# A change to a kernel

A Trainium2 kernel in Tile. Each change is traced through the code before it is run; then its result is given, and at the end why.

## The inputs

From the reference program:

~~~python
D_MODEL = 1024
BATCH = 1
SEQ = 256
DEPTH = 1
N_MEM = 256
EPS = 1e-6
FOX_HEADS = 8
FOX_HEAD_DIM = 64
FOX_WIDTH = FOX_HEADS * FOX_HEAD_DIM
Q_BLOCK = 128
GDN_HEADS = 4
GDN_HEAD_DIM = 128
GDN_WIDTH = GDN_HEADS * GDN_HEAD_DIM
CONV_WIDTH = 4
CHUNK = 64
MIX_WIDTH = FOX_WIDTH + GDN_WIDTH
IN_PROJ_SIZES = (FOX_WIDTH, FOX_WIDTH, FOX_WIDTH, FOX_HEADS,
                 GDN_WIDTH, GDN_WIDTH, GDN_WIDTH, GDN_WIDTH, GDN_HEADS, GDN_HEADS)
IN_PROJ_WIDTH = sum(IN_PROJ_SIZES)
SPLIT_POINTS = tuple(np.cumsum(IN_PROJ_SIZES)[:-1].tolist())
MEM_HEADS = 4
MEM_HEAD_DIM = D_MODEL // MEM_HEADS
D_FF = 2816
FFN_RESIDUAL_WEIGHT = 0.5
CONV_WIDTH_2 = D_MODEL
CONV_TAPS = 31
DIFF_HEADS = 8
DIFF_HEAD_DIM = 64
DIFF_V_DIM = 2 * DIFF_HEAD_DIM
QK_WIDTH = DIFF_HEADS * 2 * DIFF_HEAD_DIM
ATTN_WIDTH = DIFF_HEADS * DIFF_V_DIM
ROPE_THETA = 500000.0
ROPE_DIM = DIFF_HEAD_DIM // 4
IN_SIZES = (CONV_WIDTH_2, CONV_WIDTH_2, QK_WIDTH, QK_WIDTH, ATTN_WIDTH, D_MODEL, D_MODEL)
def setup_inputs(seed=0):
    out = dict(first_inputs(seed))
    for name, value in second_inputs(seed + 1).items():
        if name != "x":
            out[name + "_2"] = value
    return out
def setup_inputs(seed=0):
    import zlib
    import numpy as np
    out = dict(_drawn_inputs(seed))
    spreads = {}
    factors = {'ffn1_post_norm': 3.338,
     'gdn_out_norm': 3.304,
     'mix_post_norm': 2.901,
     'mem_pre_norm': 3.858,
     'mem_kv_norm': 2.733,
     'mem_post_norm': 3.343,
     'ffn2_pre_norm': 4.346,
     'ffn2_post_norm': 6.842,
     'norm1_g_2': 6.874,
     'conv_dw_b_2': 64.0,
     'conv_ln_g_2': 43.695,
     'conv_ln_b_2': 64.0,
     'b_pw2_2': 64.0,
     'q_norm_g_2': 8.0,
     'k_norm_g_2': 8.0,
     'lambda_q1_2': 64.0,
     'lambda_k1_2': 64.0,
     'lambda_q2_2': 8.0,
     'lambda_k2_2': 8.0,
     'subln_g_2': 39.775,
     'norm2_g_2': 6.784,
     'router_bias_2': 8.0}
    for name, (base, spread) in spreads.items():
        noise = np.random.default_rng([zlib.crc32(name.encode()), seed]).standard_normal(out[name].shape)
        drawn = base * np.exp(spread * noise) if base else spread * noise
        out[name] = __import__('jax').numpy.asarray(drawn.astype(out[name].dtype))
    for name, factor in factors.items():
        out[name] = (out[name] * factor).astype(out[name].dtype)
    return out
~~~

## The kernel

This version passes the check below. Parts that the changes do not touch are left out, as marked.

~~~python
import math
from contextlib import ExitStack
import concourse.bass as bass
from concourse import mybir
dt = mybir.dt
F32, F32R, I32 = dt.float32, dt.float32r, dt.int32
AF = mybir.ActivationFunctionType
ALU = mybir.AluOpType
AX = mybir.AxisListType
PSUM = bass.MemoryType.PSUM
P = 128
T = 256
D = 1024
# ... lines 14 to 22 stand in the diff
MOE_RAW = ["wx"] * WX + ["gB"] * 3 + ["xn"] * 3 + ["xT"] * 4 + ["wraw"] * NRAW
ROUTE = (2, 3, 5, 5, 6)
AHEAD = 0
GATE_POOL = (0, 2)
POOL_CONV, CONV_RATE = (3,), (5, 1)
W2 = 9
LAMBDA_INIT = 0.8 - 0.6 * math.exp(0.0)
# ... lines 30 to 36 stand in the diff
    import numpy as np
    c = np.zeros((P, CW), np.float32)
    def put(name, v):
        o, w = COFF[name]
        c[: v.shape[0], o : o + w] = v
    r, q = np.arange(P)[:, None], np.arange(P)[None, :]
    tri = r <= q
    same = r // 64 == q // 64
    put("ident", r == q)
    put("tri", tri)
    put("triblk", tri & same)
    put("blk1", same)
    c64, c32 = np.arange(64)[None], np.arange(32)[None]
    put("i64", r % 64 == c64)
    put("gmask", np.where(r % 64 <= c64, 0.0, NEG))
    a = r % 32
    put("lvl", np.concatenate(
        [(a // (2 * s) == c32 // (2 * s)) & (a % (2 * s) < s) & (c32 % (2 * s) >= s) for s in (1, 2, 4, 8, 16)], 1))
    put("i32", a == c32)
    put("self", a == np.arange(8)[None])
    diag = np.where(r >= q, 0.0, NEG)
    put("fmask", np.concatenate([diag, 0 * diag, diag], 1))
    put("tris", r < q)
    put("iota1", np.broadcast_to(q + 1, (P, P)))
    i8, j8 = np.arange(64) // 8, np.arange(64) % 8
# ... lines 62 to 67 stand in the diff
    return c
def _freqs():
    import numpy as np
    return np.power(500000.0, -np.arange(0, 16, 2) / 16.0).astype(np.float32)[None]
class Net:
    def __init__(self, tc, A, es):
        self.tc, self.nc, self.A, self.es = tc, tc.nc, A, es
        pool = lambda name, bufs, **k: es.enter_context(tc.tile_pool(name=name, bufs=bufs, **k))
        self.cst = pool("cst", 1)
        self.wraw = pool("wraw", NRAW)
# ... lines 78 to 80 left out
        self.ps = pool("ps", 8, space=PSUM)
# ... lines 82 to 90 left out
        self.h = self.cst.tile([P, 2, D], F32, name="h")
        self.now, self.todo, self.second = 0, [], []
        self.steady = {}
        self.wi, self.wx, self.xp, self.half, self.xi = 0, None, None, None, 0
    def low(self, n):
        return self.tc.high_priority(offset=-n)
    def c(self, name):
        o, w = COFF[name]
        return self.C[:, o - self.C0 : o - self.C0 + w]
    def load_consts(self, pool, first, last):
        self.C0 = COFF[first][0]
        n = sum(COFF[last]) - self.C0
        self.C = pool.tile([P, n], F32, name="C")
        self.nc.sync.dma_start(self.C, self.A["consts"][:, self.C0 : self.C0 + n])
    def psum(self, name="ps"):
        return self.ps.tile([P, 512], F32, name=name, tag="ps")
    def rstd(self, ss, n, mean, out=None, mul=1.0):
        nc = self.nc
        w = ss.shape[-1]
# ... lines 110 to 119 left out
    def split(self, hi, lo, src, eng=None):
        self.nc.scalar.copy(hi, src)
        (eng or self.nc.vector).tensor_sub(lo, src, hi.bitcast(F32))
# ... lines 123 to 131 left out
    def xT(self, tag="xT", bufs=1, kc=8):
# ... lines 133 to 153 left out
    def xtmp(self):
        if self.xp is None:
            x = self.act.tile([P, 2, 512], F32, name="xn", tag="xn", bufs=3)
            self.xp = x[:, 1]
            return x[:, 0]
        x, self.xp = self.xp, None
        return x
    def norm_T(self, src, gain, pre=None, out=None):
        nc = self.nc
        gB = self.gain(gain, D ** 0.5)
        hi, lo = out or self.xT()
        for t in range(2):
# ... lines 166 to 169 left out
            xn = [self.xtmp() for b in range(2)]
# ... lines 171 to 194 left out
    def post_norm(self, fps, gain, mul):
        nc = self.nc
        gB = self.gain(gain, mul * D ** 0.5)
# ... lines 198 to 207 left out
    def gran(self, ap, eng=None):
        nc = self.nc
        kc, n = ap.shape[0] // P, ap.shape[1]
        raw = self.raw([P, kc, n])
        nc.sync.dma_start(raw, ap.rearrange("(c p) n -> p c n", p=P))
        return self.wsplit(raw, eng)
    def raw(self, shape):
        self.wi += 1
        if self.wx is not None:
            tag = MOE_RAW[self.wi % len(MOE_RAW)]
            if tag == "wx":
                return self.wx.tile(shape, F32, name="wx", tag="wx", bufs=WX)
            if tag in ("gB", "xn"):
                return self.act.tile(shape, F32, name="wx", tag=tag, bufs=3)
            if tag == "xT":
                if self.half is None:
                    self.xi = 1 - self.xi
                    x = self.act.tile([P, 2, 1024], F32, name="wx", tag="xTl" if self.xi else "xTh", bufs=1)
                    self.half = x[:, 1]
                    x = x[:, 0]
                else:
                    x, self.half = self.half, None
                return x.rearrange("p (c n) -> p c n", c=shape[1])
        return self.wraw.tile(shape, F32, name="wraw", tag="wraw")
    def wsplit(self, raw, eng=None):
        kc, n = raw.shape[1:]
        out = []
        st = min(kc, max(1, 1024 // n))
        for c in range(0, kc, st):
            hi = self.whi.tile([P, st, n], F32R, name="whi", tag="whi")
            lo = self.wlo.tile([P, st, n], F32R, name="wlo", tag="wlo")
            self.split(hi, lo, raw[:, c : c + st], eng)
            out += [(hi[:, i], lo[:, i]) for i in range(st)]
        return out
# ... lines 242 to 264 left out
    def later(self, n):
        for _ in range(n):
# ... lines 267 to 271 left out
    def drain(self):
        for _, gens in self.steady.values():
            self.steps(gens, -1)
        self.steady = {}
        while self.todo:
            self.now = min(n for n, _ in self.todo)
# ... lines 278 to 281 left out
    def mm3(self, o, x, w, start, stop):
        nc = self.nc
        nc.tensor.matmul(o, x[0], w[0], start=start, stop=False)
        nc.tensor.matmul(o, x[0], w[1], start=False, stop=False)
        return nc.tensor.matmul(o, x[1], w[0], start=False, stop=stop)
    def lin_tok(self, xT, W, c0, n, ps, tmaj=False, eng=()):
        nc = self.nc
        K = W.shape[0] // P
        kc = min(K, 1024 // n)
        ws = []
        for k0 in range(0, K, kc):
            ws.append(list(enumerate(self.gran(W[k0 * P : (k0 + kc) * P, c0 : c0 + n], nc.gpsimd if k0 // kc in eng else None), k0)))
            def go(t, w):
                for k, hl in w:
                    x = [v[:, k, t * P : (t + 1) * P] for v in xT]
                    mm = self.mm3(ps[t][:, :n], x, hl, k == 0, k == K - 1)
                return mm
            if not tmaj:
                for t in range(2):
                    mm = go(t, ws[-1])
                self.tick(mm)
        if tmaj:
            for t in range(2):
                for w in ws:
                    mm = go(t, w)
                if t == 0:
                    self.mid(mm)
            self.tick(mm)
    def lin_wide(self, xT, W, last=True, eng=None, first=False, bias=None):
        nc = self.nc
        K = W.shape[0] // P
        ps = [[self.psum("lw") for _ in range(2)] for _ in range(2)]
        halves = [slice(b * 512, b * 512 + 512) for b in range(2)]
        def go(t, ws, n):
            for i, (k, hl) in enumerate(ws):
                x = [v[:, k, t * P : (t + 1) * P] for v in xT]
                for b, o in enumerate(halves):
                    mm = self.mm3(ps[t][b], x, [v[:, o] for v in hl], k == 0, last and k == K - 1)
                    if k == 0 and bias is not None:
                        mm = nc.tensor.matmul(ps[t][b], bias[0], bias[1][:, o], start=False, stop=False)
                if n and i % n == n - 1:
                    self.tick(mm)
            return mm
        k = 0
        while k < K:
            n = LAST if k == 0 and first or k == K - LAST else 1
            w = [(k + i, self.gran(W[(k + i) * P : (k + i + 1) * P, :], eng)[0]) for i in range(min(n, K - k))]
            for t in range(2):
                mm = go(t, w, 2 if n > 1 else t)
                if k == t == 0:
                    self.mid(mm)
            k += len(w)
        return ps
    def bias_rows(self, vec):
        nc = self.nc
        raw = self.act.tile([33, D], F32, name="brow", tag="gB", bufs=3)
        tmp = self.act.tile([33, D], F32R, name="btmp", tag="gB", bufs=3)
        w = self.mp.tile([33, D], F32R, name="bw")
        nc.sync.dma_start(raw[0:1], vec)
        nc.sync.dma_start(raw[32:33], vec)
        nc.gpsimd.memset(w.bitcast(F32), 0.0)
        nc.scalar.copy(w[0:1], raw[0:1])
        nc.scalar.copy(tmp[32:33], raw[32:33])
        nc.vector.tensor_sub(w[32:33], raw[32:33], tmp[32:33].bitcast(F32))
# ... lines 346 to 350 left out
    def ffn(self, n, pre=None):
        nc, A = self.nc, self.A
        xT = self.norm_T(self.h, A[n + "_pre_norm"], pre)
        wg, wu, wd = A[n + "_w_gate"][0], A[n + "_w_up"][0], A[n + "_w_down"][0]
        with self.tc.tile_pool(name="ffn", bufs=1) as pool:
            hh = pool.tile([P, DFF // P, T], F32R, name="hh")
            hl = pool.tile([P, DFF // P, T], F32R, name="hl")
            def glu(g, u, c0, w):
                k = slice(c0 // P, (c0 + w) // P)
                for t in range(2):
# ... lines 361 to 363 left out
                    self.at(2, lambda s=s, t=t: self.transpose_split(s, hh[:, k], hl[:, k], t))
            for c0 in range(0, DFF, 512):
                w = min(512, DFF - c0)
                g = [self.psum("g") for _ in range(2)]
                u = [self.psum("u") for _ in range(2)]
                self.lin_tok(xT, wg, c0, w, g, c0 == 0)
                self.lin_tok(xT, wu, c0, w, u)
                glu(g, u, c0, w)
            f = self.lin_wide((hh, hl), wd)
# ... lines 373 to 390 stand in the diff
        if at is None:
            r = self.act.tile([n, P], F32, name="rowsT", tag="rowsT", bufs=2)
        else:
            r = self.mp.tile([n, P], F32, name="rowsT", tag=tag, bufs={"ds": 3, "daT": 2}[tag])
        nc.sync.dma_start(r, rows)
        o = dst if dst is not None else self.mp.tile([P, n], F32, name=name)
# ... lines 397 to 400 left out
        if at is None:
# ... lines 402 to 406 left out
        return self.mp.tile([P, 4, T], dtype, name=name, tag="b4", bufs=9)
    def w2(self, name, shape=None):
        return self.mp.tile(shape or [P, 8, 64], F32, name=name, tag="w2", bufs=W2)
    def w1(self, name):
        return self.mp.tile([P, 8, 32], F32, name=name, tag="w1", bufs=8)
    def small(self, name, *shape):
        return self.mp.tile([P, *shape], F32, name=name)
    def mixer(self, pre, host):
        nc, A, tc = self.nc, self.A, self.tc
        W = A["w_in"][0]
        with tc.tile_pool(name="mix", bufs=1) as mp:
            self.mp = mp
            fv = self.b4("fvv").rearrange("p a b -> p (a b)").rearrange("p (t d) -> p t d", t=2)
            self.w2("first"), self.w1("first1")
            self.load_consts(mp, "tri", "fmask")
# ... lines 422 to 427 left out
            ps = [self.psum("fv") for _ in range(2)]
# ... lines 429 to 464 left out
    def gate_consts(self, W):
        nc, A, mp = self.nc, self.A, self.mp
# ... lines 467 to 472 left out
        bias = self.small("gbias", 16)
# ... lines 474 to 486 left out
    def gates(self, xT, gw, st):
        nc, mp = self.nc, self.mp
        xh, xl = xT
        wh, wl, bias, coef, sgn = gw
        ps = self.psum("gt")
# ... lines 492 to 501 left out
        nF, sel = mp.tile([104, T], F32R, name="nF"), mp.tile([104, 8], F32R, name="self")
# ... lines 503 to 612 left out
        ps = self.psum(name)
# ... lines 614 to 625 left out
    def gdn_k(self, st):
# ... lines 627 to 632 left out
        th = lambda v: v.rearrange("p a b -> p (a b)").rearrange("p (t h d) -> p t h d", t=2, h=4)
# ... lines 634 to 704 left out
    def inverse_setup(self, st):
# ... lines 706 to 711 left out
        mm = []
# ... lines 713 to 718 left out
        nc.vector.tensor_sub(TT, self.c("i32").unsqueeze(1).broadcast_to([P, 8, 32]), mm[0])
# ... lines 720 to 727 left out
        ps = self.psum(name)
# ... lines 729 to 743 left out
        ps = self.psum("z")
# ... lines 745 to 758 left out
        ps = self.psum("z")
# ... lines 760 to 766 left out
    def gdn_uw(self, st):
# ... lines 768 to 777 left out
        U = self.b4("u").rearrange("p a b -> p (a b)").rearrange("p (t h d) -> p t h d", t=2, h=4)
# ... lines 779 to 787 left out
    def scan_a(self, st, n):
        nc, S = self.nc, st["S"]
# ... lines 790 to 794 left out
        ps = self.psum("ws")
# ... lines 796 to 804 left out
    def scan_b(self, st, n):
        nc, S, vn = self.nc, st["S"], st["vn"]
# ... lines 807 to 843 left out
    def fox_head(self, h, n, qk, v, g, mT):
        nc, mp = self.nc, self.mp
        q, k = qk
        fmask = self.c("fmask")
# ... lines 848 to 860 left out
                nc.tensor.matmul(pS[:, a:e], g["sel"][b : b + 40, h : h + 1].broadcast_to([40, P]),
                                 g["nF"][b : b + 40, :w],
                                 start=False, stop=True)
# ... lines 864 to 905 left out
    def mem_kv(self, mp):
        nc, A = self.nc, self.A
        W = A["mem_w_kv"][0]
# ... lines 909 to 918 left out
        for c0 in range(0, D, 512):
# ... lines 920 to 923 left out
        for c0 in range(0, D, 512):
# ... lines 925 to 930 left out
        nc, A, tc = self.nc, self.A, self.tc
# ... lines 932 to 964 left out
            p = mp.tile([P, 2, T], F32, name="mp", tag="mp", bufs=3)
# ... lines 966 to 998 left out
        nc, A = self.nc, self.A
# ... lines 1000 to 1004 left out
    def ada_load(self, i, k, pool):
        ws = []
# ... lines 1007 to 1012 left out
    def ada_round(self, i, k, ws, ps):
        nc = self.nc
        for j in range(2):
            for b in range(2):
                q = 64 * j + 32 * b
                mm = nc.tensor.matmul(ps[q : q + 1, :], self.cc[:, k + j : k + j + 1],
# ... lines 1019 to 1021 left out
        nc, A = self.nc, self.A
# ... lines 1023 to 1036 left out
    def ada_jobs(self, rows, every):
        st = {}
        def round(i, k, nxt):
            if k == 0:
                st["ps"] = self.psum("ada")
            ws = st.pop("w") if "w" in st else self.ada_load(i, k, self.mp)
# ... lines 1043 to 1052 left out
    def mod_gain(self, gain, i):
        nc = self.nc
        gB, sB = self.bcast(gain), self.mod_row(i)
# ... lines 1056 to 1058 left out
    def norm_mod_T(self, gain, i, pre):
        nc = self.nc
        gB = self.mod_gain(gain, i + 1)
        hB = self.mod_row(i)
        hi, lo = self.xT()
        for t in range(2):
# ... lines 1065 to 1068 left out
            for b in range(2):
                s = slice(b * 512, b * 512 + 512)
                xn = self.xtmp()
# ... lines 1072 to 1075 left out
    def block(self, pre):
        nc, A, tc = self.nc, self.A, self.tc
        W = A["w_in_2"][0]
# ... lines 1079 to 1114 left out
    def gate(self, xT, W, s, c0, mul=None):
# ... lines 1116 to 1134 left out
        A = self.A
# ... lines 1136 to 1173 left out
    def conv_norm(self, y, n):
        nc, mp = self.nc, self.mp
# ... lines 1176 to 1190 left out
        def mean():
            for _, gens in self.steady.values():
                self.steps(gens, -1)
            out.append(mp.tile([P, 8, T], F32, name="csq", tag="cu", bufs=1))
# ... lines 1195 to 1204 left out
        def norm():
            pr = spread(rs, "rsB")
            out.append(mp.tile([P, 8, T], F32R, name="cyh", tag="cu", bufs=1))
            out.append(mp.tile([P, 8, T], F32R, name="cyl", tag="dqT"))
            hi, lo = out
            for c in (0, 4):
                o = slice(c, c + 4)
                nc.vector.tensor_mul(y[:, o], y[:, o], pr)
                for i in range(c, c + 4):
                    nc.scalar.activation(y[:, i], y[:, i], AF.Silu, scale=self.lng[:, i : i + 1],
                                         bias=self.lnb[:, i : i + 1])
# ... lines 1216 to 1220 left out
        nc, A, mp = self.nc, self.A, self.mp
# ... lines 1222 to 1245 left out
    def lambdas(self):
        nc, A, mp = self.nc, self.A, self.mp
# ... lines 1248 to 1266 left out
        for g, mul in (("q_norm_g_2", 1.0), ("k_norm_g_2", 8.0)):
            gB = mp.tile([P, 64], F32, name=g)
# ... lines 1269 to 1272 left out
    def diff_v(self, xT, W, v, b, tmaj=False):
        ps = [self.psum("dv") for _ in range(2)]
# ... lines 1275 to 1278 left out
        nc, mp = self.nc, self.mp
        cs, sn = self.rope
        ps = [self.psum("dq") for _ in range(2)]
# ... lines 1282 to 1310 left out
    def attn_steps(self, hg, dT, v, sg):
        nc, mp = self.nc, self.mp
# ... lines 1313 to 1349 left out
        def out(h):
# ... lines 1351 to 1362 left out
            y = self.xtmp().rearrange("p (t h d) -> p t h d", t=2, h=2)
# ... lines 1364 to 1369 left out
            nc.vector.tensor_reduce(ss, jk, AX.X, ALU.add)
# ... lines 1371 to 1377 left out
            self.at(2 * j, lambda h=h0 + j: scores(h))
            self.at(2 * j + 3, lambda h=h0 + j: trans(h))
            self.at(2 * j + 4, lambda h=h0 + j: out(h))
    def moe(self, pre):
# ... lines 1382 to 1399 stand in the diff
                upd(t)
            self.wx = None
            self.overflow(h2t, U, gB)
    def logits(self, t, xf, wr, lg):
        nc = self.nc
        for k in range(8):
            mm = nc.tensor.matmul(lg[:, t], xf[:, k, t * P : (t + 1) * P], wr[0][:, k], start=k == 0, stop=k == 7)
        return mm
    def moe_norm(self, pre, each):
        nc, A, mp = self.nc, self.A, self.mp
        th = mp.tile([P, 2, D], F32R, name="h2h")
        tl = mp.tile([P, 2, D], F32R, name="h2l")
        xf = mp.tile([P, 8, T], F32, name="xf", tag="xeh", bufs=LB)
        gB = self.mod_gain(A["norm2_g_2"], 4)
        hB = self.mod_row(3)
        hi, lo = self.xT()
        xs = []
        for t in range(2):
            if pre is not None:
                pre(t)
            x = self.halves(self.h, t)
            xn = [self.xtmp() for _ in range(2)]
            xs.append(xn)
            for b, eng in enumerate((nc.vector, nc.gpsimd)):
                eng.tensor_mul(xn[b], x[b], gB[:, b * 512 : b * 512 + 512])
            rs = self.sumsq(x)
            tp = []
            for b in (1, 0):
                v = nc.vector.scalar_tensor_tensor(xn[b], xn[b], rs, hB[:, b * 512 : b * 512 + 512], ALU.mult, ALU.add)
            for b in (1, 0):
                pt = self.psum("tp")
                for c in range(4):
                    nc.tensor.transpose(pt[:, c * P : (c + 1) * P], xn[b][:, c * P : (c + 1) * P], self.ident)
                o = slice(4 * b, 4 * b + 4), slice(t * P, (t + 1) * P)
                tp.append((o, pt.rearrange("p (c t) -> p c t", c=4)))
                a = nc.scalar.copy(xf[:, o[0], o[1]], tp[-1][1])
            mm = each(t, xf)
            for o, pt in tp:
                self.split(hi[:, o[0], o[1]], lo[:, o[0], o[1]], pt)
        with self.low(600):
            for t in range(2):
                for b in range(2):
                    s = slice(b * 512, b * 512 + 512)
                    self.split(th[:, t, s], tl[:, t, s], xs[t][b], nc.gpsimd)
        return (hi, lo), (th, tl), (mm, a, v)
    def router_weights(self):
        nc, A, mp = self.nc, self.A, self.mp
        w = mp.tile([P, 8, 64], F32, name="wr", tag="GT", bufs=3)
        nc.sync.dma_start(w, A["w_router_2"][0].rearrange("(c p) n -> p c n", p=P))
        bB = mp.tile([P, 64], F32, name="rbB")
        nc.sync.dma_start(bB, A["router_bias_2"].broadcast_to([P, 64]))
        return w, bB
    def route(self, lg, wr):
        nc, mp = self.nc, self.mp
        bB = wr[1]
        E = 64
        tris, ones, jrow = self.c("tris"), self.ones, self.c("iota1")
        mk = lambda n, w=64: mp.tile([P, 2, w], F32, name=n)
        col = lambda n, w=1: mp.tile([E, w], F32, name=n)
        sc, ch, sel, gates = mk("scores"), mk("choice"), mk("sel"), mk("gates")
        c, n, rem, n128 = col("cnt"), col("nSLQ", 3), col("rem"), col("n128")
        hS, nL, hQ = n[:, 0:1], n[:, 1:2], n[:, 2:3]
        ix, ix1 = col("ix", 6), col("ix1", 3)
        Sel, Off = col("Sel", NSUB), col("Off", NSUB)
# ... lines 1464 to 1471 stand in the diff
        for t in range(2):
            for g in range(8):
                nc.vector.max(m8[:, t, g], ch[:, t, 8 * g : 8 * g + 8])
        gs = mk("gs", 8)
# ... lines 1476 to 1482 left out
        low = self.c("low8").rearrange("p (i j) -> p i j", i=8).unsqueeze(1).broadcast_to([P, 2, 8, 8])
        nc.vector.tensor_mul(c2, c2, low)
        nc.vector.tensor_add(c1, c1, c2)
        gm = mk("gm", 8)
        nc.vector.tensor_reduce(gm, c1, AX.X, ALU.add)
# ... lines 1488 to 1496 left out
            nc.vector.max(v8[:, t], ch[:, t])
            nc.vector.match_replace(mr[:, t], v8[:, t], ch[:, t], 2.0 * NEG)
        nc.vector.tensor_tensor(sel, mr, ch, ALU.is_lt)
        def counts():
# ... lines 1501 to 1507 stand in the diff
            nc.vector.tensor_scalar(hS, rem, 32.5, None, ALU.is_gt)
            nc.vector.scalar_tensor_tensor(hQ, rem, 0.5, hS, ALU.is_gt, ALU.subtract)
        def index():
            pi = self.psum("idx")
            nc.tensor.matmul(pi[:E, 0:3], tris[:E, :E], n, start=True, stop=True)
            nc.tensor.matmul(pi[:E, 3:6], ones[:E, :E], n, start=True, stop=True)
            nc.vector.tensor_scalar(ix1, pi[:E, 0:3], 1.0, None, ALU.add)
            d, g = col("ud", NL), col("ug", NL)
            nc.vector.tensor_scalar(d, jrow[:E, :NL], ix1[:, 1:2], None, ALU.subtract)
            nc.vector.tensor_scalar(g, d, nL, None, ALU.is_lt)
            o1, o2, o3 = slice(0, 4 * NL), slice(4 * NL, 4 * NL + 2 * NS), slice(Q0, Q0 + NQ)
            grp = lambda a, k: a.rearrange("e (u i) -> e u i", i=k)
            wide = lambda a, k: a.unsqueeze(2).broadcast_to([E, a.shape[1], k])
            nc.vector.scalar_tensor_tensor(grp(Sel[:, o1], 4), wide(d, 4), -0.5, wide(g, 4), ALU.is_gt, ALU.mult)
            nc.vector.tensor_scalar(grp(Sel[:, o2], 2), wide(jrow[:E, :NS], 2), ix1[:, 0:1], hS,
# ... lines 1523 to 1533 stand in the diff
            pid = self.psum("ids")
            nc.tensor.matmul(pid[:1, :NSUB], self.c("ecol")[:E], Sel, start=True, stop=True)
            nc.vector.tensor_copy(ids, pid[:1, :NSUB])
        def places():
            den = mp.tile([P, 2], F32, name="den")
            nc.vector.tensor_mul(gates, sel, sc)
            nc.vector.tensor_reduce(den, gates, AX.X, ALU.add)
# ... lines 1541 to 1544 left out
            nc.tensor.matmul(pp[:E, 0:P], sel[:, 0], tris, start=True, stop=True)
            nc.tensor.matmul(pp[:E, P:T], sel[:, 0], ones, start=True, stop=False)
            nc.tensor.matmul(pp[:E, P:T], sel[:, 1], tris, start=False, stop=True)
            for t in range(2):
                nc.tensor.transpose(pg[:E, t * P : (t + 1) * P], sel[:, t], self.ident)
                nc.tensor.transpose(pg[:E, T + t * P : T + (t + 1) * P], gates[:, t], self.ident)
            nc.scalar.copy(pmT, pg[:E, :T])
            nc.scalar.copy(gT, pg[:E, T:])
            nc.vector.scalar_tensor_tensor(pmT, pp[:E, :T], 1.0, pmT, ALU.add, ALU.mult)
        def columns():
            U["Pu"], U["gU"] = self.unit_cols(pmT, gT, Sel, Off, "s")
# ... lines 1556 to 1569 stand in the diff
        return self.lin_wide((hh, hl), A["w_sh_down_2"][0], last=False, eng=nc.gpsimd)
    def slots(self, h2t, Pu, gU, u0, nb, L):
        nc, mp = self.nc, self.mp
        th, tl = h2t
        ns, n = 4 * nb, 128 * nb
        G = mp.tile([P, 2, 256], F32R, name="G", tag="G", bufs=2)[:, :, :n]
        nc.vector.tensor_tensor(
            G.rearrange("p t (u s) -> p t u s", s=32),
            self.c("iota1")[:, 0:32].unsqueeze(1).unsqueeze(1).broadcast_to([P, 2, ns, 32]),
            Pu[:, :, u0 : u0 + ns].unsqueeze(3).broadcast_to([P, 2, ns, 32]), ALU.is_equal)
        if L:
            xe = [mp.tile([P, 8, 256], F32R, name="xe" + i, tag="xe" + i, bufs=LB)[:, :, :n] for i in "hl"]
        else:
            xe = [mp.tile([P, 8, P], F32, name="xe", tag="xe", bufs=2)]
        for c in range(0, 8, 2):
            ps = self.psum("gx")
            for i in range(2):
                f = slice((c + i) * P, (c + i + 1) * P)
                j = 0
                for t in range(2):
                    for h in (th, tl):
# ... lines 1591 to 1593 left out
            if L:
                self.split(xe[0][:, c : c + 2], xe[1][:, c : c + 2], pv)
# ... lines 1596 to 1600 left out
        for b in range(nb):
            for t in range(2):
                nc.tensor.matmul(pg[:, 8 * b : 8 * b + 8], G[:, t, b * P : (b + 1) * P],
                                 gU[:, t, u0 + 4 * b : u0 + 4 * b + 4].rearrange("p u i -> p (u i)"),
# ... lines 1605 to 1607 left out
        nc.vector.tensor_mul(gm[:, :nb], pg[:, : 8 * nb].rearrange("p (b u i) -> p b u i", b=nb, u=4),
                             self.c("sel4").unsqueeze(1).unsqueeze(3).broadcast_to([P, nb, 4, 2]))
        nc.vector.tensor_reduce(gs[:, :nb], gm[:, :nb].rearrange("p b u i -> p b (u i)"), AX.X, ALU.add)
        pt = self.psum("GT")
        for b in range(nb):
            for t in range(2):
                nc.tensor.transpose(pt[:, b * T + t * P : b * T + (t + 1) * P],
                                    G[:, t, b * P : (b + 1) * P].bitcast(F32), self.ident)
# ... lines 1616 to 1625 stand in the diff
                W, o = (A["w_exp_gu_2"], 2 * i) if i < 4 else (A["w_exp_down_2"], i - 4)
                src = W[0][bass.ds(e, 1)].rearrange("o (c p) n -> p (o c) n", p=P)
                nc.sync.dma_start(w, src[:, o : o + w.shape[1]])
                out[j].append(w)
        return out
    def glu(self, ps, gate, r, ahead):
        nc, mp = self.nc, self.mp
        s = mp.tile([P, 256], F32, name="es", tag="es", bufs=3)
        nc.scalar.activation(s[:r], ps[:r, :256], AF.Silu)
        nc.vector.scalar_tensor_tensor(s[:r], s[:r], gate[:r], ps[:r, 256:], ALU.mult, ALU.mult)
        ahead()
        pt = self.psum("ehT")
        for c in range(2):
            nc.tensor.transpose(pt[:, c * r : (c + 1) * r], s[:r, c * P : (c + 1) * P], self.ident[:r, :r])
        return pt[:, : 2 * r].rearrange("p (c s) -> p c s", c=2)
    def ysplit(self, y, r=P):
        yh = self.mp.tile([P, 512], F32R, name="yh", tag="yh", bufs=2)
        yl = self.mp.tile([P, 512], F32R, name="yl", tag="yl", bufs=2)
        self.split(yh[:r], yl[:r], y[:r])
        return yh[:r], yl[:r]
    def scatter(self, y, b, GT, acc, last, r=P):
        nc = self.nc
        yh, yl = self.ysplit(y, r)
        for t in range(2):
            g = GT[:r, t * P : (t + 1) * P]
            nc.tensor.matmul(acc[t][b], g, yh, start=False, stop=False)
            nc.tensor.matmul(acc[t][b], g, yl, start=False, stop=last)
    def unit_L(self, w, xe, gate, put, ahead):
        nc, mp = self.nc, self.mp
        xh, xl = xe
        ps = self.psum("eg")
        for k in range(0, 8, 2):
            for i, (hi, lo) in enumerate(self.wsplit(w[k // 2])):
                c = k + i
                nc.tensor.matmul(ps, xh[:, c], hi, start=c == 0, stop=False)
                nc.tensor.matmul(ps, xh[:, c], lo, start=False, stop=False)
                nc.tensor.matmul(ps, xl[:, c], hi, start=False, stop=c == 7)
        pt = self.glu(ps, gate, P, ahead)
        hh = mp.tile([P, 2, P], F32R, name="ehh", tag="ehh", bufs=2)
        hl = mp.tile([P, 2, P], F32R, name="ehl", tag="ehl", bufs=2)
        self.split(hh, hl, pt)
        wd = self.wsplit(w[4]) + self.wsplit(w[5])
        for b in range(2):
            y = self.psum("y")
            o = slice(b * 512, b * 512 + 512)
            for c, (hi, lo) in enumerate(wd):
                nc.tensor.matmul(y, hh[:, c], hi[:, o], start=c == 0, stop=False)
                nc.tensor.matmul(y, hh[:, c], lo[:, o], start=False, stop=False)
                nc.tensor.matmul(y, hl[:, c], hi[:, o], start=False, stop=c == 1)
            put(b, y)
    def unit_cols(self, pmT, gT, Sel, Off, tag):
        nc, mp = self.nc, self.mp
        E, n = Sel.shape
        nOff = mp.tile([E, n], F32, name="nOff" + tag)
        nc.vector.tensor_scalar(nOff, Off, -1.0, None, ALU.mult)
        pu = self.psum("Pu")
        pg = self.psum("gU")
        for t in range(2):
            s = slice(t * P, (t + 1) * P)
            o = slice(t * n, (t + 1) * n)
            nc.tensor.matmul(pu[:, o], pmT[:, s], Sel, start=True, stop=False)
            nc.tensor.matmul(pu[:, o], self.ones[:E], nOff, start=False, stop=True)
            nc.tensor.matmul(pg[:, o], gT[:, s], Sel, start=True, stop=True)
# ... lines 1689 to 1692 left out
        self.split(gU[:, :, :, 0], gU[:, :, :, 1], pv)
        return Pu, gU
    def unit_multi(self, ws, n, xe, gate, put, ahead):
        nc, mp = self.nc, self.mp
        r = n * len(ws)
        ps = self.psum("eg")
        for k in range(8):
            for i, w in enumerate(ws):
                o = slice(n * i, n * i + n)
                nc.tensor.matmul(ps[o], xe[:, k, o], w[k // 2][:, k % 2], start=k == 0, stop=k == 7)
        pt = self.glu(ps, gate, r, ahead)
        hT = mp.tile([P, 2, P], F32, name="ehT", tag="ehT", bufs=2)
        nc.scalar.copy(hT[:, :, :r], pt)
        for b in range(2):
            y = self.psum("y")
            for c in range(2):
                for i, w in enumerate(ws):
                    o = slice(n * i, n * i + n)
# ... lines 1711 to 1725 stand in the diff
                return
            kind, i = seq[q]
            nb = 2 if kind == "L" else 1
            if i % nb == 0:
                ready[kind, i // nb] = self.slots(h2t, Pu, gU, first[kind] + 4 * i, min(nb, cnt[kind] - i), kind == "L")
        slots(0)
        for q, (kind, i) in enumerate(seq):
            last = q == len(seq) - 1
            nb = 2 if kind == "L" else 1
            u0 = first[kind] + 4 * i
            xe, GT, gs = ready[kind, i // nb]
            ahead = lambda: slots(q + 1)
            j = i % nb
# ... lines 1739 to 1750 stand in the diff
        nc, mp, tc = self.nc, self.mp, self.tc
        E = 64
        n, ix = U["n"], U["ix"]
        col = lambda nm, w=1: mp.tile([E, w], F32, name="ov" + nm)
        cnt, nx, xs, ok, nxi = col("c"), col("n", 4), col("x", 4), col("k", 4), mp.tile([1, 1], I32, name="ovi")
        nc.vector.memset(cnt, 0.0)
        for i, cap in enumerate((NS, NL, NQ)):
# ... lines 1758 to 1760 left out
        nc.vector.tensor_scalar(xs[:, 0:1], ix[:, 0:1], -float(NS), nx[:, 1:2], ALU.add, ALU.add)
        nc.vector.tensor_scalar(xs[:, 2:3], ix[:, 2:3], -float(NQ), nx[:, 3:4], ALU.add, ALU.add)
        for i in range(2):
            o = slice(2 * i + 1, 2 * i + 2)
            nc.vector.tensor_scalar(xs[:, o], ix[:, 1:2], i - float(NL), None, ALU.add)
            nc.vector.tensor_scalar(ok[:, o], n[:, 1:2], i + 0.5, None, ALU.is_gt)
        nc.vector.tensor_scalar(ok[:, 0:1], ix[:, 0:1], NS - 0.5, n[:, 0:1], ALU.is_gt, ALU.mult)
        nc.vector.tensor_scalar(ok[:, 2:3], ix[:, 2:3], NQ - 0.5, n[:, 2:3], ALU.is_gt, ALU.mult)
        total = nc.values_load(nxi[0:1, 0:1], min_val=0, max_val=96)
        with tc.For_i(0, total):
            hit, sel, off = col("h", 4), col("s", 4), col("o", 4)
            nc.vector.scalar_tensor_tensor(hit, xs, cnt, ok, ALU.is_equal, ALU.mult)
            nc.vector.tensor_reduce(sel[:, 0:1], hit, AX.X, ALU.add)
            nc.vector.tensor_copy(sel[:, 1:4], sel[:, 0:1].broadcast_to([E, 3]))
# ... lines 1775 to 1780 stand in the diff
            nc.tensor.matmul(pid[:1, :1], self.c("ecol")[:E], sel[:, 0:1], start=True, stop=True)
            ids = mp.tile([1, 1], I32, name="oid")
# ... lines 1783 to 1789 stand in the diff
                    ps = self.psum("ov")
                    g = GT[:, 0, t * P : (t + 1) * P]
                    nc.tensor.matmul(ps, g, yh, start=True, stop=False)
                    nc.tensor.matmul(ps, g, yl, start=False, stop=True)
                    s = slice(b * 512, b * 512 + 512)
                    v = self.xtmp()
                    nc.vector.tensor_mul(v, ps, gB[:, s])
                    nc.vector.tensor_add(self.h[:, t, s], self.h[:, t, s], v)
            self.unit_L(w, [x[:, :, :P] for x in xe], gs[:, 0:1], put, lambda: None)
            nc.vector.tensor_scalar(cnt, cnt, 1.0, None, ALU.add)
    def store(self, pre):
        o = self.A["out"][0].rearrange("(t p) d -> p t d", p=P)
        for t in range(2):
            if pre is not None:
                pre(t)
            self.nc.sync.dma_start(o[:, t], self.h[:, t])
def _net(tc, A, stages):
    with ExitStack() as es:
        net = Net(tc, A, es)
# ... lines 1809 to 1848 left out
    arrays, A = {}, {}
# ... lines 1850 to 1852 left out
        A[name] = nc.dram_tensor("in_" + name, a.shape, dt.from_np(a.dtype), kind="ExternalInput").ap()
    for name, a in (("consts", _consts()), ("freqs", _freqs())):
        arrays["in_" + name] = a
        A[name] = nc.dram_tensor("in_" + name, a.shape, F32, kind="ExternalInput").ap()
# ... lines 1857 to 1861 left out
~~~

## The check

Each version is built for the chip and then run in the instruction-level simulator with its race detector on. The run must end, and the outputs must be finite and agree with the reference within bounds. A version can fail by a data race, a semaphore race, a deadlock, NaN or inf, wrong values, a read of memory that it has not written, or a refusal by the build. The simulator fills memory that was never written with NaN and refuses most reads of bytes that still belong to an earlier tile. Tile gives a tile its slot at its first write; tiles of one tag take their slots in the order in which the code first writes them, while other ready work may be reordered; a deadlock over slots is found when the kernel is built. The race detector takes semaphore waits and drains, with what follows from them, as order. Queue order serves between TensorE's matmuls and transposes, except in the row-tile case below; on another engine it does not order a compute instruction's write after an earlier compute instruction's read, whatever the distance. It also counts as data races, when nothing orders them, two engines on one PSUM bank and 32-partition quadrant, reads included; two matmuls from different row tiles of one tiling mode into one bank and quadrant; and two Pool instructions in which different Q7 cores both read or both write the same 16 partitions, the cores being counted from each operand's start partition. A wait on an engine's compute instruction covers its earlier compute instructions. Most reads of SBUF or PSUM bytes last written under another tensor's name are refused, padding included.

## Change 1, to the kernel above

~~~diff
--- before.py
+++ after.py
@@ -14,9 +14,10 @@
 EPS = 1e-6
 DFF = 2816
 NEG = -1e30
-NL, NS, NQ = 14, 10, 29
+NL, NS, NQ, NX = 14, 10, 27, 2
 Q0 = 4 * NL + 2 * (NS + NS % 2)
-NSUB = Q0 + 4 * ((NQ + 3) // 4)
+X0 = Q0 + 4 * ((NQ + 3) // 4)
+NSUB = X0 + 2 * NX
 NRAW, WX, LB, LAST = 4, 6, 1, 4
 SHARED_POOL = (1, 2, 3)
 SEQL = (0.16, 0.7, 0.4)
@@ -30,7 +31,8 @@
 TWO_PI = (6.28125, 0.0019350051879882812, 3.0199159819567533e-07)
 COFF, CW = {}, 0
 for _n, _w in (("ident", P), ("tri", P), ("triblk", P), ("blk1", P), ("i64", 64), ("gmask", 64), ("lvl", 5 * 32),
-               ("i32", 32), ("self", 8), ("fmask", 3 * P), ("tris", P), ("iota1", P), ("low8", 64), ("ecol", 1), ("sel4", 4), ("sub", NSUB)):
+               ("i32", 32), ("self", 8), ("fmask", 3 * P), ("tris", P), ("iota1", P), ("low8", 64), ("ecol", 1), ("sel4", 4), ("base", 1), ("xsel", 2 * NX), ("xoff", 2 * NX),
+               ("sub", NSUB)):
     COFF[_n] = (CW, _w)
     CW += _w
 def _consts():
@@ -62,6 +64,10 @@
     put("low8", np.broadcast_to(j8 < i8, (P, 64)))
     put("ecol", np.arange(P)[:, None])
     put("sel4", r // 32 == np.arange(4)[None])
+    put("base", 64 * (r < NX))
+    x = r == np.arange(2 * NX) // 2
+    put("xsel", x)
+    put("xoff", x * (np.arange(2 * NX) % 2 * 32))
     i = np.arange(NSUB)
     i = np.where(i < 4 * NL, i % 4, np.where(i < Q0, (i - 4 * NL) % 2, 0))
     put("sub", np.broadcast_to(32 * i, (P, NSUB)))
@@ -373,18 +379,28 @@
             return self.post_norm(f, A[n + "_post_norm"], 0.5)
     def psum_feat(self, name="pf"):
         return [self.psum(name)[:, :T] for _ in range(4)]
-    def lin_feat(self, xT, W, c0, ps, eng=(), fine=False):
+    def lin_feat_raw(self, W, c0=0):
+        raw = []
+        for k0 in range(0, W.shape[0], 2 * P):
+            raw.append(self.raw([P, 2, 512]))
+            self.nc.sync.dma_start(raw[-1], W[k0 : k0 + 2 * P, c0 : c0 + 512].rearrange("(c p) n -> p c n", p=P))
+        return raw
+    def lin_feat(self, xT, W, c0, ps, raw=None, eng=()):
         nc = self.nc
         xh, xl = xT
         K = W.shape[0] // P
         for k0 in range(0, K, 2):
-            for k, w in enumerate(self.gran(W[k0 * P : (k0 + 2) * P, c0 : c0 + 512], nc.gpsimd if k0 // 2 in eng else None), k0):
+            if raw is None:
+                ws = self.gran(W[k0 * P : (k0 + 2) * P, c0 : c0 + 512])
+            else:
+                ws = self.wsplit(raw[k0 // 2], nc.gpsimd if k0 // 2 in eng else None)
+            for k, w in enumerate(ws, k0):
                 for m in range(4):
                     hi, lo = [v[:, m * P : (m + 1) * P] for v in w]
                     nc.tensor.matmul(ps[m], hi, xh[:, k], start=k == 0, stop=False)
                     nc.tensor.matmul(ps[m], hi, xl[:, k], start=False, stop=False)
                     mm = nc.tensor.matmul(ps[m], lo, xh[:, k], start=False, stop=k == K - 1)
-                if fine or k % 2:
+                if raw is not None or k % 2:
                     self.tick(mm)
     def cols(self, rows, n, name="cols", dst=None, at=None, tag="ds"):
         nc = self.nc
@@ -1382,18 +1398,22 @@
         nc, A, tc = self.nc, self.A, self.tc
         with tc.tile_pool(name="moe", bufs=1) as mp:
             self.mp = mp
-            self.wx, self.wi = mp, -1
             wr = self.router_weights()
             self.load_consts(mp, "tris", "sub")
             lg = self.psum("lg")[:, : 2 * 64].rearrange("p (t e) -> p t e", t=2)
+            shared = self.lin_feat_raw(A["w_sh_gu_2"][0])
             h2T, h2t, last = self.moe_norm(pre, lambda t, xf: self.logits(t, xf, wr, lg))
+            self.wi = -1
+            self.wx, fixed = mp, self.expert_weights(range(NX))
+            self.wx, wx = None, self.wx
             U = self.route(lg, wr)
             with ExitStack() as es:
                 for i in last:
                     es.enter_context(tc.issue_after(i.ins))
-                acc = self.shared(h2T)
+                acc = self.shared(h2T, shared)
             self.drain()
-            self.experts(h2t, U, acc)
+            self.wx = wx
+            self.experts(h2t, U, acc, fixed)
             gB = self.mod_row(5)
             upd = self.add_gated(acc, gB)
             for t in range(2):
@@ -1464,8 +1484,10 @@
         ids = mp.tile([1, NSUB], I32, name="ids")
         pmT, gT = mp.tile([E, T], F32, name="pmT"), mp.tile([E, T], F32, name="gT")
         U = dict(ids=ids, pmT=pmT, gT=gT, n=n, ix=ix)
-        nc.gpsimd.memset(Sel, 0.0)
-        nc.gpsimd.memset(Off, 0.0)
+        base = self.c("base")[:E]
+        for a, k in ((Sel, "xsel"), (Off, "xoff")):
+            nc.gpsimd.memset(a[:, :X0], 0.0)
+            nc.gpsimd.tensor_copy(a[:, X0:], self.c(k)[:E])
         nc.scalar.activation(sc, lg, AF.Sigmoid)
         nc.vector.tensor_add(ch, sc, bB.unsqueeze(1).broadcast_to([P, 2, 64]))
         m8 = mp.tile([P, 2, 8, 8], F32, name="m8")
@@ -1501,7 +1523,7 @@
             pc = self.psum("cnt")
             for t in range(2):
                 nc.tensor.matmul(pc[:E, 0:1], sel[:, t], ones[:, 0:1], start=t == 0, stop=t == 1)
-            nc.vector.tensor_copy(c, pc[:E, 0:1])
+            nc.vector.tensor_scalar(c, pc[:E, 0:1], base, 0.0, ALU.subtract, ALU.max)
             nc.vector.tensor_scalar(nL, c, 192.5, None, ALU.is_gt)
             nc.vector.scalar_tensor_tensor(nL, c, 64.5, nL, ALU.is_gt, ALU.add)
             nc.vector.scalar_tensor_tensor(rem, nL, -128.0, c, ALU.mult, ALU.add)
@@ -1523,11 +1545,11 @@
                                     ALU.is_equal, ALU.mult)
             nc.vector.tensor_scalar(Sel[:, o3], jrow[:E, :NQ], ix1[:, 2:3], hQ, ALU.is_equal, ALU.mult)
             sub = self.c("sub")[:E]
-            nc.vector.tensor_scalar(n128, nL, 128.0, None, ALU.mult)
+            nc.vector.tensor_scalar(n128, nL, 128.0, base, ALU.mult, ALU.add)
             nc.vector.scalar_tensor_tensor(grp(Off[:, o1], 4), wide(d, 4), 128.0, grp(sub[:, o1], 4),
                                            ALU.mult, ALU.add)
-            nc.vector.tensor_mul(Off[:, o1], Off[:, o1], Sel[:, o1])
-            o = slice(4 * NL, NSUB)
+            nc.vector.scalar_tensor_tensor(Off[:, o1], Off[:, o1], base, Sel[:, o1], ALU.add, ALU.mult)
+            o = slice(4 * NL, X0)
             nc.vector.scalar_tensor_tensor(Off[:, o], sub[:, o], n128, Sel[:, o], ALU.add, ALU.mult)
             nc.vector.tensor_copy(ix, pi[:E, 0:6])
         def experts():
@@ -1556,14 +1578,14 @@
         for i, f in zip(ROUTE, (counts, index, experts, places, columns)):
             self.at(i, f)
         return U
-    def shared(self, h2T):
+    def shared(self, h2T, raw):
         nc, A, mp = self.nc, self.A, self.mp
         ps = self.psum_feat("sh")
-        self.lin_feat(h2T, A["w_sh_gu_2"][0], 0, ps, SHARED_POOL, True)
+        self.lin_feat(h2T, A["w_sh_gu_2"][0], 0, ps, raw, SHARED_POOL)
         hh = mp.tile([P, 2, T], F32R, name="shh", tag="yh", bufs=2)
         hl = mp.tile([P, 2, T], F32R, name="shl", tag="yl", bufs=2)
         for m in range(2):
-            s = self.xtmp()[:, :T]
+            s = mp.tile([P, 256], F32, name="es", tag="es", bufs=3)
             nc.scalar.activation(s, ps[m], AF.Silu)
             nc.vector.tensor_mul(s, s, ps[m + 2])
             self.split(hh[:, m], hl[:, m], s)
@@ -1616,10 +1638,11 @@
         GT = mp.tile([P, 2, T], F32R, name="GT", tag="GT", bufs=3)
         nc.scalar.copy(GT[:, :nb], pt[:, : nb * T].rearrange("p (b t) -> p b t", b=nb))
         return xe, GT, gs
-    def expert_weights(self, ids, us):
-        nc, A, mp = self.nc, self.A, self.mp
-        es = [nc.sync.value_load(ids[0:1, u : u + 1], min_val=0, max_val=63) for u in us]
-        out = [[] for _ in us]
+    def expert_ids(self, ids, us):
+        return [self.nc.sync.value_load(ids[0:1, u : u + 1], min_val=0, max_val=63) for u in us]
+    def expert_weights(self, es):
+        nc, A = self.nc, self.A
+        out = [[] for _ in es]
         for i in range(6):
             for j, e in enumerate(es):
                 w = self.raw([P, 2, 512] if i < 4 else [P, 1, D])
@@ -1711,15 +1734,15 @@
                     nc.tensor.matmul(y[o], hT[:, c, o], w[4 + c][:, 0, b * 512 : b * 512 + 512],
                                      start=c == 0, stop=c == 1)
             put(b, y)
-    def experts(self, h2t, U, acc):
+    def experts(self, h2t, U, acc, fixed):
         ids, Pu, gU = U["ids"], U["Pu"], U["gU"]
         nS, nQ = (NS + 1) // 2, (NQ + 3) // 4
         seq = [(SEQL[0] + (i + 0.5) / NL * SEQL[1], "L", i) for i in range(NL)]
         seq += [((i + SEQL[2]) / nS, "S", i) for i in range(nS)]
         seq += [((i + 1.0) / nQ if i < nQ - 1 else 0.0, "Q", i) for i in range(nQ)]
-        seq = [q[1:] for q in sorted(seq)]
-        first = dict(L=0, S=4 * NL, Q=Q0)
-        cnt = dict(L=NL, S=nS, Q=nQ)
+        seq = [("X", 0)] + [q[1:] for q in sorted(seq)]
+        first = dict(L=0, S=4 * NL, Q=Q0, X=X0)
+        cnt = dict(L=NL, S=nS, Q=nQ, X=1)
         ready = {}
         def slots(q):
             if q == len(seq):
@@ -1739,12 +1762,12 @@
             xj = [x[:, :, j * P : (j + 1) * P] for x in xe]
             GTj, gate = GT[:, j], gs[:, j : j + 1]
             if kind == "L":
-                w = self.expert_weights(ids, [u0])[0]
+                w = self.expert_weights(self.expert_ids(ids, [u0]))[0]
                 self.unit_L(w, xj, gate, lambda b, y: self.scatter(y, b, GTj, acc, last), ahead)
             else:
-                n = 64 if kind == "S" else 32
-                k = min(NS - 2 * i, 2) if kind == "S" else min(NQ - 4 * i, 4)
-                ws = self.expert_weights(ids, [u0 + n // 32 * v for v in range(k)])
+                n, k = dict(S=(64, min(NS - 2 * i, 2)), Q=(32, min(NQ - 4 * i, 4)), X=(64, NX))[kind]
+                ws = fixed if kind == "X" else self.expert_weights(
+                    self.expert_ids(ids, [u0 + n // 32 * v for v in range(k)]))
                 self.unit_multi(ws, n, xj[0], gate,
                                 lambda b, y: self.scatter(y, b, GTj, acc, last, n * k), ahead)
     def overflow(self, h2t, U, gB):
@@ -1775,6 +1798,8 @@
             nc.vector.tensor_add(off[:, 0:1], hit[:, 0:1], hit[:, 2:3])
             nc.vector.scalar_tensor_tensor(off[:, 0:1], off[:, 0:1], n[:, 1:2], hit[:, 3:4], ALU.mult, ALU.add)
             nc.vector.tensor_scalar(off[:, 0:1], off[:, 0:1], 128.0, None, ALU.mult)
+            nc.vector.scalar_tensor_tensor(off[:, 0:1], sel[:, 0:1], self.c("base")[:E], off[:, 0:1],
+                                           ALU.mult, ALU.add)
             for i in range(1, 4):
                 nc.vector.scalar_tensor_tensor(off[:, i : i + 1], sel[:, 0:1], 32.0 * i, off[:, 0:1], ALU.mult, ALU.add)
             pid = self.psum("ids")
@@ -1783,7 +1808,7 @@
             nc.vector.tensor_copy(ids, pid[:1, :1])
             Pu, gU = self.unit_cols(U["pmT"], U["gT"], sel, off, "o")
             xe, GT, gs = self.slots(h2t, Pu, gU, 0, 1, True)
-            w = self.expert_weights(ids, [0])[0]
+            w = self.expert_weights(self.expert_ids(ids, [0]))[0]
             def put(b, y):
                 yh, yl = self.ysplit(y)
                 for t in range(2):
~~~

### Trace

1. The hunks in order.
- Constants: NQ 29→27, NX=2. Q0 = 56+20 = 76, X0 = 76+28 = 104, NSUB = 108 (before: 76+32 = 108).
- COFF and `_consts`: new columns "base" (1), "xsel" (4), "xoff" (4), between "sel4" and "sub".
- `lin_feat_raw`: four raw loads [P,2,512]. `lin_feat` takes `raw`.
- `moe`: the shared weights load first, and the weights of experts 0 and 1 load early with `wx` set. `wx` is None during `route` and `shared`. Tags wraw, wx, gB, xn.
- `route`: Sel and Off filled by Pool; `c`, `n128` and `Off` take `base`.
- `shared`: `s` moves from tag xn to tag es.
- `expert_ids` is split off; `expert_weights` takes indices.
- `experts`: unit X comes first, using `fixed`.
- `overflow`: the offset adds `base`.

2. Do the constants load? `load_consts(mp, "tris", "sub")` spans the new names. `xsel` is [128,4], with row 0 set in columns 0,1 and row 1 in columns 2,3. `xoff` gives 0,32,0,32. The widths match `a[:, X0:]`, 4 columns. C grows by 36 bytes.

3. Do the wraw slots suffice? `lin_feat_raw` runs with `wx` None, so K=1024 gives four tiles of tag wraw, with NRAW=4. They are freed by `wsplit` in `shared`. The fixed weights start at `wi=-1`, so the indices run 0..11. MOE_RAW holds wx at 0-5, gB at 6-8, xn at 9-11, xT at 12-15 and wraw at 16-19. No fixed tile takes wraw. `lin_wide` in `shared` takes wraw through `gran` after those splits, so the four tiles cause no cycle. The body of `mod_row` is left out.

4. Which fixed tile gets which tag? The order is i outer, j inner. i=0,1,2 take wx (6 of 6). i=3 takes gB twice. i=4 takes gB (j=0) and xn (j=1). i=5 takes xn twice. All three gB slots and all three xn slots are therefore held until unit X's matmuls, which follow `shared` and `drain`.

5. Are those slots released by earlier owners? In `moe_norm`, `xtmp` is called four times, giving two xn tiles (three if `xp` was pending), plus whatever `pre` takes. Their last reader is the low-priority split into th/tl, which needs no new xn or gB slot. gB from `mod_gain` and hB from `mod_row` are last read inside the t loop. The fixed DMAs wait on those releases and then proceed.

6. Does anything between need gB or xn? `shared` formerly used `self.xtmp()`, which would have required a fourth xn slot. The change replaces it with tag es (bufs=3, two tiles), closing that cycle. The printed `route` lines use only `mp` tiles and PSUM. `lin_wide` is called without bias. The next gB request is `self.mod_row(5)` after `experts`. Deferred jobs run by `tick` from `pre` are left out.

7. Does the sync queue block? The fixed DMAs use constant indices, with no `value_load`. Those at index 10 and 11 wait for the th/tl splits on GpSimd. The later `lin_wide` loads wait for wraw releases. The splits depend on neither, so any queue order drains.

8. The ring after `shared`. `lin_wide` calls `raw` twice (K=2, `n=LAST` branch or single steps), and `wi` increments even when `wx` is None. So `wi` = 13 on entry to `experts`. After X, the sorted sequence starts with Q unit i=6 (key 0.0), with k = min(27-24,4) = 3 and 18 tiles. Indices 14..31 map to xT(2), wraw(4), wx(6), gB(3), xn(3), xT none, since 31 mod 20 = 11. The xT pair is one tile with two halves; `half` is None on entry because no xT was taken earlier. h2T's last reader is `shared`. All tags stay within their bufs.

9. A full Q unit needs 4×6 = 24 tiles against a ring of 20. In `unit_multi` the 16 gate/up tiles come first (i<4) and are released as the k loop proceeds: tiles 0-3 are free after k=1. Tiles 20-23 (i=5) reuse those slots. One risk is a shared xT tile with halves at both ends: a window starting on index 13 or 15 shares the tile with the previous unit's last tile, written and read earlier. The wrap reaching index 12 needs the xTl slot held by window tile 0, an i=0 tile, released after k=1. The down matmuls come later on TensorE, so no cycle arises at any phase. In `unit_L` six tiles fit trivially.

10. Pool ops: `memset(a[:, :X0])` and `tensor_copy(a[:, X0:], self.c(k)[:E])`. All operands are SBUF and start at partition 0, so the same Q7 core handles the same 16 partitions in each. The two write disjoint columns, and every column of Sel and Off is written before `unit_cols` reads them. With NQ=27, column 103 stays zero.

11. Operands with `base`. `tensor_scalar(c, pc, base, 0.0, subtract, max)` has one PSUM tensor, one fp32 pointer scalar and one immediate. `scalar_tensor_tensor(Off, Off, base, Sel)` has all SBUF inputs from partition 0, the equal start partitions that the Trainium skill's "VectorE: DVE Perf Modes" says the compiler demands. Both are legal.

12. Routing values. For expert 0 with count 100: c = 36, nL = 0, hS = 1, n128 = 64, offsets 64 and 96, covering positions 65..128. X covers 1..64 through xoff 0 and 32. For count 40: c = 0, X alone, with empty slots matching nothing. For count 256: c = 192, nL = 1, rem = 64, L offset 64+128d, S offset 192. `Off + base` is multiplied by Sel, so unselected columns stay 0. The overflow term `sel*base + off` adds 64 likewise. Experts 0 and 1 need fewer Q slots; any excess over 27 goes to `overflow`, whose cap loop uses NQ, and the units number at most 96.

13. Unit X. `slots(h2t, Pu, gU, 104, 1, False)` reads columns 104..107, inside NSUB = 108. n=64, k=2, r=128: expert 0 on partitions 0-63, expert 1 on 64-127, the shape of an S unit. `scatter` adds into `acc` with `start=False` after `lin_wide` opened the groups. PSUM: `pu[:, o]` needs 2×108 = 216 columns.

14. `bass.ds(e, 1)` now gets a Python int; its definition is left out. The slice yields [1, rows, n], which the rearrange accepts. Ticks: `raw is not None` replaces `fine`, giving 8 ticks in the `lin_feat` of `shared`, so ROUTE jobs fire at the same points. Other callers of `lin_feat` are left out; the diff shows none changed. SBUF gains no new tag; es is merely first written earlier.

15. Weighing. The riskiest new access is the fixed weights holding all gB and xn slots across `route` and `shared`. It is closed by `s = mp.tile(..., tag="es", bufs=3)` and by `self.wx, wx = None, self.wx`, which keeps `lin_wide` on wraw. No printed line leads to a certain fault. The remaining risk is a slot deadlock from left-out code. The forecast is a pass.

Verdict before the run: it passes the check (chance of passing: 72 in 100).

### Result

The version deadlocked.

~~~text
DeadlockException: Deadlock detected!
Tile wraw_9153 (needed by I-9154, InstDMACopy from kernel.py::1651) is waiting for a slot of tag 'wraw' (without tag= or offset=, a tile's tag is its name) of pool 'wraw' (bufs=4); all of that tag's slots are held by wraw_9145, wraw_9147, wraw_9149, wraw_9151.
Tile G_9709 (needed by I-9710, InstTensorTensor from kernel.py::1598) is waiting for a slot of tag 'G' (without tag= or offset=, a tile's tag is its name) of pool 'moe' (bufs=2); all of that tag's slots are held by G_9458, G_9533.
If the tiles on a line above must be live at the same time, raise bufs= for their tag or give some of them another tag.
  line 1883, in kernel: with tile.TileContext(nc) as tc:
~~~

## Trying a fix

The message has wraw_9153, filled by the copy of `expert_weights` at line 1651, waiting while wraw_9145 to wraw_9151 hold all four slots. Steps 3 and 4 place no fixed tile on that tag. But `self.wx, fixed = mp, self.expert_weights(range(NX))` evaluates its whole right side before it assigns, so `raw` still sees `self.wx` as None and all twelve fixed tiles take wraw. Four fill it; unit X, their only reader, needs the other eight and comes after `lin_wide`, which wants wraw too. The wait for G_9709, behind G_9458 and G_9533, is likely a consequence of the stalled units. A repair must set `self.wx` before the call. Raising NRAW would only pay for the wrong tag. The later `self.wx, wx = None, self.wx` reads first and is right.

~~~diff
--- before.py
+++ after.py
@@ -1405,5 +1405,6 @@
             h2T, h2t, last = self.moe_norm(pre, lambda t, xf: self.logits(t, xf, wr, lg))
             self.wi = -1
-            self.wx, fixed = mp, self.expert_weights(range(NX))
+            self.wx = mp
+            fixed = self.expert_weights(range(NX))
             self.wx, wx = None, self.wx
             U = self.route(lg, wr)
~~~

With `self.wx` set first, the twelve tiles take six wx, three gB and three xn slots, and wraw is left to the shared weights. The count `wi` is the same as before, so the units still start at index 14. The new risk is that gB and xn stay full until unit X; a left-out job that asks for either during `shared` would deadlock. The printed lines show none, so a pass is likely. Chance of passing: 83 in 100.

The patched version passed the check.

The run confirms that setting `self.wx` first clears both waits of the message, so the wait on G followed from the other; the patched version was not run on a chip. The patch cures the fault for the check: the tiles move to the intended tags, with no order added and no part of the change given up. The try's words that a left-out job asking for gB or xn "would deadlock" are too strong: it would only if unit X had to wait for that job.

## Why change 1 failed

The deciding rule is the check's: tiles of one tag are first written in the order of the code. The "lw" tiles of `lin_wide` share tag "ps" with unit X's "eg" and "gx" tiles and come before them, but their weights need slots that `gran` takes only after every fixed tile. So the reader that would free the slots waits behind a load that waits for those slots.

Before the change `self.wx` was set on entry to `moe`, and each unit loaded its weights just before use.

On a chip. The build stops while the instructions are being ordered, so no program exists and nothing reaches a chip.

The trace in hindsight. Step 1 misread the hunk: "the weights of experts 0 and 1 load early with `wx` set". Step 3 built on it: "No fixed tile takes wraw … so the four tiles cause no cycle." It was assumed, without checking, that the assignment to `self.wx` precedes the call on the same line. The hunk deletes `self.wx, self.wi = mp, -1`, and `__init__` leaves `wx` None.

Step 4's tag table is therefore false for the failing version; it describes the patched version. Steps 5 to 7 examine waits of the fixed tiles on gB and xn that arise only there. Step 7's conclusion that any queue order drains is false for the failing version, where the `lin_wide` loads never get their slots. Step 6 is also wrong that `self.mod_row(5)` is the next gB request, since `raw` hands out gB inside `experts`.

Step 15 names the wrong risk, and its "No printed line leads to a certain fault" is false: the printed tuple assignment leads to one. Keeping `lin_wide` on wraw, which it counts as a safeguard, is part of the failing version's cycle and harmless once the fixed tiles leave that tag. The counts in steps 8 and 13 (`wi` = 13, 18 tiles, columns 104..107) hold. Two slips did not decide the result. Step 9 gives index 12 the slot xTl, but the first xT request falls on index 14 and takes xTl, so index 12 takes xTh. Step 12's "Experts 0 and 1 need fewer Q slots" fails for a count of 80: c is then 16, which takes a Q slot where an L unit served before.

To carry over. When a change sets a field that selects a pool or tag near the call that allocates, check the field's value at the moment of the call; in a tuple assignment the right side runs first. Then count the prefetched tiles against that tag's bufs, and look for later tiles of the tag that must be written before their reader can run.
